# A change to a kernel

A Trainium2 kernel in Tile. Each change is traced through the code before it is run; then its result is given, and at the end why.

## The inputs

From the reference program:

~~~python
D_MODEL = 1024
BATCH = 1
SEQ = 256
DEPTH = 2
D_MIX = 1024
M_HEADS = 4
M_HEAD_DIM = 96
M_WIDTH = M_HEADS * M_HEAD_DIM
M_CHUNK = 128
CONV_WIDTH = 4
A_HEADS = 6
A_NOPE = 64
A_ROPE = 32
A_QK_DIM = A_NOPE + A_ROPE
A_V_DIM = 64
A_WIDTH = A_HEADS * A_V_DIM
A_Q_RANK = 256
A_KV_RANK = 128
ROPE_THETA = 10000.0
Q_BLOCK = 128
C_GROUPS = 4
C_GROUP_DIM = 64
C_WIDTH = C_GROUPS * C_GROUP_DIM
C_CHUNK = 128
IN_SIZES = (M_WIDTH, M_WIDTH, M_WIDTH, M_WIDTH, M_HEADS, M_HEADS,
            A_Q_RANK, A_KV_RANK, A_ROPE, C_WIDTH, C_WIDTH)
D_IN = 4 * M_WIDTH + 2 * M_HEADS + A_Q_RANK + A_KV_RANK + A_ROPE + 2 * C_WIDTH
N_GROUPS = 4
EXPERTS_PER_GROUP = 8
N_EXPERTS = N_GROUPS * EXPERTS_PER_GROUP
TOP_K = 2
D_EXPERT = 256
MOE_BLOCK = 256
EPS = 1e-6
DEPTH_2 = 1
HEAD_DIM = 64
N_HEADS_MOBA = 8
N_HEADS_SB = 8
WIDTH_MOBA = N_HEADS_MOBA * HEAD_DIM
WIDTH_SB = N_HEADS_SB * HEAD_DIM
MOBA_BLOCK = 256
MOBA_TOPK = 3
MOBA_Q_CHUNK = 16
SB_Q_BLOCK = 128
REL_BUCKETS = 32
def setup_inputs(seed=0):
    out = dict(first_inputs(seed))
    for name, value in second_inputs(seed + 1).items():
        if name != "x":
            out[name + "_2"] = value
    return out
def setup_inputs(seed=0):
    import zlib
    import numpy as np
    out = dict(_drawn_inputs(seed))
    spreads = {}
    factors = {'m_conv_b': 3.403,
     'a_q_norm': 4.251,
     'a_q_head_norm': 4.554,
     'a_k_head_norm': 3.703,
     'c_v_norm': 8.0,
     'mix_out_norm': 3.014,
     'ffn_norm': 2.776,
     'b_group': 7.808,
     'b_expert': 4.423,
     'norm_w_2': 8.0,
     'merge_gate_b_2': 41.656,
     'q_norm_w_2': 8.0,
     'k_norm_w_2': 8.0,
     'rel_bias_2': 5.98}
    for name, (base, spread) in spreads.items():
        noise = np.random.default_rng([zlib.crc32(name.encode()), seed]).standard_normal(out[name].shape)
        drawn = base * np.exp(spread * noise) if base else spread * noise
        out[name] = jnp.asarray(drawn.astype(out[name].dtype))
    for name, factor in factors.items():
        out[name] = (out[name] * factor).astype(out[name].dtype)
    return out
~~~

## The kernel

This version passes the check below. Parts that the changes do not touch are left out, as marked.

~~~python
import math
from contextlib import ExitStack
import numpy as np
import concourse.bass as bass
import concourse.tile as tile
from concourse import mybir
from concourse._compat import with_exitstack
F32 = mybir.dt.float32
F32R = mybir.dt.float32r
BF = mybir.dt.bfloat16
I32 = mybir.dt.int32
AF = mybir.ActivationFunctionType
OP = mybir.AluOpType
AX = mybir.AxisListType.X
PSUM = bass.MemoryType.PSUM
SP = mybir.EngineType.SP
L = 2
D = 1024
NEG = -1e30
EPS = 1e-6
NE = 32
STATIC = 8
WIDE = 12
SLOTS = 64
ROUNDS = [(64, [a, a + 1]) if a < WIDE else (32, list(range(a, a + 4))) for a in (0, 2, 12, 16, 4, 6, 20, 24, 8, 10, 28)]
NR = len(ROUNDS)
LOADS = (0, 1, 4, 2, 3, 5, 6, 7, 8, 9, 10)
LATE = [e for r in ROUNDS[-2:] for e in r[1]]
N8 = dict(w=5, hi=2, lo=2, h=2, a=6, b=3, y=1, x=1)
N2 = dict(a=2, b=3, c=5)
NPS = dict(acc=4, a=2, b=2)
EARLY = (6, 8, 10)
W_IN_CHUNKS = (256, 256, 256, 256, 200, 192, 192, 96, 256, 256, 256)
W_IN_OFF = [0]
for _c in W_IN_CHUNKS:
    W_IN_OFF.append(W_IN_OFF[-1] + _c)
VC = dict(attn=0, ffn=8, mix=16, conv_w=24, conv_b=56, gate=64, aq=66, akv=68, qh=69, kh=70, bs=71)
NVC = 75
RC = dict(qr=0, kr=32, cv=64, bias=320)
NRC = 356
ORDER2 = (0, 1, 2, 3, 4, 5, 8, 9, 10, 11, 12, 13, 6, 7, 14, 15, 16, 17, 18, 19, 20, 21, 22, 23)
CC = {}
_o = 0
for _n, _w in (("ident", 128), ("le", 128), ("iota", 64), ("place", 1), ("place32", 1), ("desc8", 8), ("desc4", 4), ("neg_gt", 128),
               ("neg_lt", 128), ("neg_ge", 128), ("lt", 128), ("tri", 128), ("bucket", 384), ("freq", 16)):
    CC[_n] = (_o, _o + _w)
    _o += _w
NCC = _o
NKEEP = CC["neg_gt"][0]
V2 = dict(norm=0, gb=8, qn=24, kn=25, rel=26)
NV2 = 34
def consts_array():
    c = np.zeros((128, NCC), np.float32)
    def put(n, a):
        lo, hi = CC[n]
        c[:a.shape[0], lo:hi] = a
    p = np.arange(128)[:, None]
    f = np.arange(128)[None, :]
    put("ident", (p == f).astype(np.float32))
    put("neg_gt", np.where(p > f, NEG, 0).astype(np.float32))
# ... lines 61 to 77 left out
    put("place32", p % 32 + 1.0)
    put("desc8", np.broadcast_to(8 - np.arange(8, dtype=np.float32), (128, 8)))
    put("desc4", np.broadcast_to(4 - np.arange(4, dtype=np.float32), (128, 4)))
    e = np.arange(0, 32, 2, dtype=np.float32) / np.float32(32)
    inv = np.float32(1.0) / np.power(np.float32(10000.0), e).astype(np.float32)
# ... lines 83 to 85 left out
def block_kernel(ctx: ExitStack, tc: tile.TileContext, A, out):
    nc = tc.nc
    cp = ctx.enter_context(tc.tile_pool(name="consts", bufs=1))
    bp = ctx.enter_context(tc.tile_pool(name="big", bufs=1))
    sp = ctx.enter_context(tc.tile_pool(name="small", bufs=2))
    pp = ctx.enter_context(tc.tile_pool(name="psum", bufs=4, space=PSUM))
    dp = ctx.enter_context(tc.tile_pool(name="dram", bufs=1, space=bass.MemoryType.DRAM))
    def shaped(v, shape):
        if len(shape) == 3:
            return v.rearrange("p (a b) -> p a b", a=shape[1])
        if len(shape) == 4:
            return v.rearrange("p (a b c) -> p a b c", a=shape[1], b=shape[2])
        return v
    def big(tag, shape, dt=F32, name="b8"):
        n = int(np.prod(shape[1:]))
        assert n <= 2048
        t = bp.tile([128, 2048], dt, name=name, tag=f"b8_{tag}", bufs=N8[tag])
        return shaped(t[:, :n], shape)
    def bigs(tag, *shapes):
        t = bp.tile([128, 2048], F32, name="b8", tag=f"b8_{tag}", bufs=N8[tag])
        o, r = 0, []
        for sh in shapes:
            n = int(np.prod(sh[1:]))
            r.append(shaped(t[:, o:o + n], sh))
            o += n
        assert o <= 2048
        return r
    def mid(tag, shape, dt=F32, name="m2"):
        n = int(np.prod(shape[1:]))
        assert n <= 512
        t = bp.tile([128, 512], dt, name=name, tag=f"m2_{tag}", bufs=N2[tag])
        return shaped(t[:, :n], shape)
    shared = dict(cum="row", slotT="rb", o1="kr", o2="krs", rest="ka_", t8="kb_", slot="krr", wg="cos_qr", lg="sin_qr", lb="cos_kr", ab="sin_kr",
                  key0="ang", key1="kk", sk="qsc", idm="sqk2", perm="ka_", permb="gc", slotp="krs")
    def small(shape, dt=F32, name="t", bufs=1):
        return sp.tile(shape, dt, name=name, tag=shared.get(name, name), bufs=bufs)
    def mm(tag):
        return pp.tile([128, 512], F32, name="mm", tag=f"ps_{tag}", bufs=NPS[tag])
    def acc():
        return mm("acc")
    queue, loaded, nxt, lent = [], {}, [0], [False]
    order, expert = [], {}
    free = ["w"] * N8["w"]
    def late(key, tag):
        return tag in ("x", "hi", "lo") and key[2] in LATE
    def pump():
        while nxt[0] < len(queue):
            key, ap = queue[nxt[0]]
# ... lines 134 to 136 left out
            if not fit:
                break
            tag = max(fit, key=lambda t: t != "w")
            free.remove(tag)
            t = bp.tile([128, 2048], F32, name="w", tag=f"b8_{tag}", bufs=N8[tag])
            if callable(ap):
                ap = ap()
            for part in (slice(0, 1024), slice(1024, 2048)) if nxt[0] == 0 else (slice(0, ap.shape[1]),):
                nc.sync.dma_start(t[:, part], ap[:, part])
            loaded[key] = t[:, :ap.shape[1]], tag
            nxt[0] += 1
    def reclaim():
        free[:] = [t for t in free if t == "w"]
        lent[0] = False
    def lend(tag, n):
        lent[0] = True
        free.extend([tag] * n)
        pump()
    def take(key):
        return loaded[key][0]
    def done(*keys):
        for k in keys:
            t = loaded.pop(k)[1]
            if t == "w" or lent[0]:
                free.append(t)
        pump()
    def following(l):
        if l < L:
            return ("in", l, 0), A["w_in"][l][:, :8 * W_IN_OFF[1]]
        return ("in2", ORDER2[0]), A["w_in_2"][ORDER2[0]]
    def chunk_of(l, e, c):
        def ap():
            if e not in expert:
                expert[e] = nc.values_load(order[0][0:1, e - STATIC:e - STATIC + 1], engines=[SP], min_val=1,
                                           max_val=NE - STATIC)
            return A["w_e"][l, bass.ds(expert[e] + (STATIC - 1), 1), c].rearrange("e p n -> p (e n)")
        return (("e", l, e, c), A["w_e"][l, e, c] if e < STATIC else ap)
    for l in range(L):
        ex = []
        rounds = [ROUNDS[i][1] for i in LOADS]
        for now, before in zip(rounds + [[]], [[]] + rounds):
# ... lines 178 to 199 left out
    def split(w):
        n = w.shape[1]
        hi = big("hi", [128, n], F32R, name="whi")
        lo = big("lo", [128, n], F32R, name="wlo")
        for s_ in (slice(0, n // 2), slice(n // 2, n)):
            nc.scalar.activation(hi[:, s_], w[:, s_], AF.Copy)
            nc.vector.tensor_sub(lo[:, s_], w[:, s_], hi[:, s_].bitcast(F32))
        return hi, lo
    def bc(ap, axis, n):
        sh = list(ap.shape)
        sh.insert(axis, n)
        return ap.unsqueeze(axis).to_broadcast(sh)
    eng_i = [0]
    def copy(o, i):
        eng_i[0] ^= 1
        if eng_i[0]:
            nc.scalar.activation(o, i, AF.Copy)
        else:
            nc.vector.tensor_copy(o, i)
    def copy_scaled(o, i, s):
        eng_i[0] ^= 1
        if eng_i[0]:
            nc.scalar.activation(o, i, AF.Identity, bias=0.0, scale=s)
        else:
            nc.vector.tensor_scalar(o, i, s, None, op0=OP.mult)
    def load_row(l):
        t = small([128, NRC], name="row", bufs=1)
        (nc.scalar if l else nc.sync).dma_start(t, A["row"][l:l + 1, :].to_broadcast([128, NRC]))
        row.append(t)
    C = cp.tile([128, NKEEP], F32, name="C")
    nc.scalar.dma_start(C[:, :128], A["consts"][:, :128])
# ... lines 231 to 233 left out
    vec = [cp.tile([128, NVC], F32, name=f"vec{l}") for l in range(L)]
    nc.scalar.dma_start(vec[0], A["vec"][0])
    C0 = big("b", [128, NCC - NKEEP], name="C0")
    pos_i = cp.tile([128, 2], I32, name="pos_i")
    pump()
    v2 = cp.tile([128, NV2], F32, name="v2")
    nc.sync.dma_start(C0, A["consts"][:, NKEEP:])
    nc.sync.dma_start(pos_i, A["pos"].rearrange("(j p) -> p j", p=128))
    row = []
    load_row(0)
    nc.sync.dma_start(C[:, 128:], A["consts"][:, 128:NKEEP])
    nc.sync.dma_start(vec[1], A["vec"][1])
    nc.sync.dma_start(v2, A["vec2"])
    def cc(n):
        a, b = CC[n]
        return C[:, a:b] if b <= NKEEP else C0[:, a - NKEEP:b - NKEEP]
    ident = cc("ident")
    bfc = {n: cp.tile([128, 128], BF, name=f"bf_{n}") for n in ("ident", "neg_gt", "neg_lt", "neg_ge", "lt")}
    ones = cp.tile([128, 1], F32, name="ones")
    nc.vector.memset(ones, 1.0)
    nident = cp.tile([128, 4], F32, name="nident")
    nc.vector.tensor_scalar(nident[96:100], ident[96:100, 96:100], -1.0, None, op0=OP.mult)
    ones_bf = cp.tile([128, 1], BF, name="ones_bf")
    nc.vector.memset(ones_bf, 1.0)
    def rsqrt(v):
        n = v.shape[1]
        c = (3.0 / 8) ** 0.2
        y, t = small([128, 24], name="rs_y", bufs=2)[:, :n], small([128, 24], name="rs_t", bufs=2)[:, :n]
        nc.vector.tensor_scalar(y.bitcast(I32), v.bitcast(I32), -0.5, 1597463007.0, op0=OP.mult, op1=OP.add)
        nc.vector.scalar_tensor_tensor(t, y, -0.5 * c, y, op0=OP.mult, op1=OP.mult)
        nc.vector.tensor_mul(t, t, v)
        nc.vector.scalar_tensor_tensor(y, t, 1.5 * c, y, op0=OP.add, op1=OP.mult)
        nc.vector.tensor_mul(t, y, y)
        nc.vector.tensor_mul(t, t, v)
        nc.vector.scalar_tensor_tensor(t, t, -2.251600503921509, t, op0=OP.add, op1=OP.mult)
        nc.vector.scalar_tensor_tensor(v, t, 2.2813665866851807, y, op0=OP.add, op1=OP.mult)
    def rsq(v, scale=1.0, eps=EPS):
        nc.vector.tensor_scalar(v, v, scale, eps, op0=OP.mult, op1=OP.add)
        rsqrt(v)
    dwide = dp.tile([128, 8, 384], F32, name="dwide")
    def bias_lines():
        relx = cp.tile([33, 8], F32, name="relx")
        nc.vector.tensor_copy(relx[:32], v2[:32, V2["rel"]:V2["rel"] + 8])
        nc.vector.memset(relx[32:33], 1.0)
        ps = mm("b")
        nc.tensor.matmul(ps[:8, :384], relx, cc("bucket")[:33], start=True, stop=True)
        line = mid("b", [128, 384], name="line")[:8]
        nc.vector.tensor_copy(line, ps[:8, :384])
        dline = dp.tile([8, 384], F32, name="dline")
        nc.scalar.dma_start(dline, line)
        nc.scalar.dma_start(dwide, bass.AP(tensor=dline.tensor, offset=dline.offset, ap=[[0, 128], [384, 8], [1, 384]]))
    sinT = cp.tile([128, 2, 16], F32, name="sinT")
    cosT = cp.tile([128, 2, 16], F32, name="cosT")
    def rope_tables():
        posf = cp.tile([128, 2], F32, name="posf")
# ... lines 289 to 293 left out
        BIG = 1.5 * 2.0 ** 23
# ... lines 295 to 306 left out
    def warm(n):
        ps = mm("b")
        for _ in range(n):
            nc.tensor.matmul(ps, ones_bf.to_broadcast([128, 128]), ones_bf.to_broadcast([128, 512]), start=True, stop=True)
    def add_x(po, scale=None):
        for n in range(2):
            for j in range(2):
                xa = x[:, j, n * 512:(n + 1) * 512]
                if scale is None:
                    nc.vector.tensor_add(xa, xa, po[j][n])
                else:
                    nc.vector.scalar_tensor_tensor(xa, po[j][n], scale, xa, op0=OP.mult, op1=OP.add)
    def square(s4, j, n):
        junk = mid("a", [128, 512], name="junk")
        nc.scalar.activation(junk, x[:, j, n * 512:(n + 1) * 512], AF.Square, scale=1.0 / 32,
                             accum_out=s4[:, j, n:n + 1])
    def norm(s4):
        r = small([128, 2], name="rx", bufs=2)
        nc.vector.scalar_tensor_tensor(r, s4[:, :, 0], EPS, s4[:, :, 1], op0=OP.add, op1=OP.add)
        rsqrt(r)
        return r
    def norm_stats():
        s4 = small([128, 2, 2], name="ss4")
        for n in range(2):
            for j in range(2):
                square(s4, j, n)
        return norm(s4)
    def across(r):
        ps = mm("b")
        for j in range(2):
            nc.tensor.matmul(ps[:, j * 128:(j + 1) * 128], r[:, j:j + 1].to_broadcast([128, 128]), ident, start=True,
                             stop=True)
        rb = small([128, 256], name="rb", bufs=1)
        nc.vector.tensor_copy(rb, ps[:, :256])
        return rb
    def transpose_x(gain):
        hT, lT = big("h", [128, 8, 256], F32R, name="hT"), big("h", [128, 8, 256], F32R, name="lT")
        for k2 in range(4):
            ps = mm("ab"[k2 % 2]).rearrange("p (a b) -> p a b", a=2)
            for a in range(2):
                k = 2 * k2 + a
                for j in range(2):
                    nc.tensor.transpose(ps[:, a, j * 128:(j + 1) * 128], x[:, j, k * 128:(k + 1) * 128], ident)
                hilo(hT[:, k], lT[:, k], ps[:, a], gain[:, k:k + 1])
        return hT, lT
    def hilo(h, l, src, scale):
        nc.scalar.activation(h, src, AF.Identity, bias=0.0, scale=scale)
        nc.vector.scalar_tensor_tensor(l, src, scale, h.bitcast(F32), op0=OP.mult, op1=OP.subtract)
    def mm3(ps, st, mv, first, last):
        nc.tensor.matmul(ps, st[0], mv[0], start=first, stop=False)
        nc.tensor.matmul(ps, st[0], mv[1], start=False, stop=False)
        nc.tensor.matmul(ps, st[1], mv[0], start=False, stop=last)
    def chan(ps, hT, w, c0, n, na=2, K=8):
        for k in range(K):
            for a in range(na):
                mm3(ps[:n, a], [t[:, k, c0 + a * n:c0 + (a + 1) * n] for t in w], [t[:, k] for t in hT],
                    k == 0 and a == 0, k == K - 1 and a == na - 1)
    def tokm(ps, hT, w, n, K=8):
        for k in range(K):
            for j in range(2):
                mm3(ps[:, j], [t[:, k, j * 128:(j + 1) * 128] for t in hT], [t[:, k, :n] for t in w],
                    k == 0 and j == 0, k == K - 1 and j == 1)
    ready = {}
    def prepare(key):
        if key not in ready:
            ready[key] = split(take(key))
            done(key)
    def chunks(key, k):
        prepare(key)
        i = split_keys.index(key) + 1
        if i < len(split_keys) and split_keys[i] in loaded and split_keys[i][:2] == key[:2]:
            prepare(split_keys[i])
        return [t.rearrange("p (k c) -> p k c", k=k) for t in ready.pop(key)]
    def mixer(l):
        if l:
            load_row(l)
        V, R = vec[l], row[l]
        def vc(n, w=1, lo=0, hi=128):
            return V[lo:hi, VC[n]:VC[n] + w]
        def win(i):
            return chunks(("in", l, i), 8)
# ... lines 388 to 397 left out
        rb = across(r)
# ... lines 399 to 462 left out
        kr = small([128, 2, 32], name="kr", bufs=1)
# ... lines 464 to 474 left out
        krs = small([128, 2, 32], name="krs", bufs=1)
# ... lines 476 to 492 left out
        ka_ = small([128, 2, 32], name="ka_", bufs=1)
        kb_ = small([128, 2, 32], name="kb_", bufs=1)
        krr = small([128, 2, 32], name="krr", bufs=1)
# ... lines 496 to 505 left out
        for src, dst, g in ((q.rearrange("p j (h c) -> p j h c", h=6), qT, "qh"), (kf, kT, "kh")):
# ... lines 507 to 518 left out
        for h3 in range(2):
            hs = range(3 * h3, 3 * h3 + 3)
            P = big("a", [128, 3, 384], name="P")
# ... lines 522 to 544 left out
            PT = big("a", [128, 3, 384], name="PT")
# ... lines 546 to 552 left out
        for j in range(2):
            ps = mm("a")[:, :384].rearrange("p (a b) -> p a b", a=6)
            for h in range(6):
                PT = PTs[h // 3][:, h % 3]
# ... lines 557 to 618 left out
        with tc.high_priority(offset=200):
            G = slice(96, 100)
# ... lines 621 to 630 left out
            nc.vector.tensor_tensor_scan(M[G], u[G], u[G], 0.0, op0=OP.max, op1=OP.max)
            nc.vector.scalar_tensor_tensor(bm[G], M[G], -1.0, g1[G], op0=OP.mult, op1=OP.subtract)
            pg = mm("b")
            for i, t in enumerate((u, bm)):
                for j in range(2):
                    nc.tensor.transpose(pg[:, (2 * i + j) * 4:(2 * i + j) * 4 + 4], t[G, j * 128:(j + 1) * 128],
                                        ident[G, 96:100])
            gc = small([128, 2, 2, 4], name="gc")
            nc.vector.tensor_copy(gc.rearrange("p i j h -> p (i j h)"), pg[:, :16])
            nc.scalar.activation(gc[:, 1], gc[:, 1], AF.Exp)
            nc.vector.tensor_scalar(gc[:, 1], gc[:, 1], 1e18, None, op0=OP.min)
        with tc.high_priority(offset=40):
            cw, cb = V[:, VC["conv_w"]:VC["conv_w"] + 32].rearrange("p (t j) -> p t j", t=8), vc("conv_b", 8)
            cv_ = big("b", [128, 8, 256], name="conv")
            for t in (1, 5, 0, 4, 2, 6, 3, 7):
                if t % 4 == 0:
                    nc.vector.tensor_scalar(cv_[:96, t], cx[:96, t], cw[:96, t, 3:4], cb[:96, t:t + 1], op0=OP.mult, op1=OP.add)
                else:
                    nc.scalar.activation(cv_[:96, t], cx[:96, t], AF.Identity, bias=cb[:96, t:t + 1],
                                         scale=cw[:96, t, 3:4])
# ... lines 651 to 657 left out
        with tc.high_priority(offset=200):
# ... lines 659 to 661 left out
            for h2 in range(2):
                Wm = mid("b", [128, 2, 256], name="Wm")
                pw = mm("b").rearrange("p (a b) -> p a b", a=2)
                for a in range(2):
                    h = 2 * h2 + a
                    nc.tensor.matmul(pw[:, a], sel[h], M[G], start=True, stop=False)
                    nc.tensor.matmul(pw[:, a, 0:128], bfc["ident"], bfc["neg_gt"], start=False, stop=True)
                    nc.scalar.activation(Wm[:, a], pw[:, a], AF.Exp, bias=gc[:, 0, 0, h:h + 1])
                pS = mm("b").rearrange("p (a b) -> p a b", a=2)
                for a in range(2):
# ... lines 672 to 677 left out
            for h in range(4):
                nc.tensor.matmul(pw[:, h], sel[h], M[G, 128:256], start=True, stop=False)
                nc.tensor.matmul(pw[:, h], bfc["ident"], bfc["neg_gt"], start=False, stop=True)
                nc.scalar.activation(Wb[:, h], pw[:, h], AF.Exp, bias=gc[:, 0, 1, h:h + 1])
                nc.tensor.matmul(pS[:, h], cv_[:96, 4 + h, 128:256], cv_[:96, h, 128:256], start=True, stop=True)
            nc.vector.scalar_tensor_tensor(PTb, pS, kscale, Wb, op0=OP.mult, op1=OP.mult)
        eng_i[0] = 1
        va_, mo = bigs("b", [128, 2, 388], [128, 2, 384])
        va = va_.rearrange("p j (h c) -> p j h c", h=4)
        nc.gpsimd.memset(va[:, :, :, 96:97], 1.0)
        for i in range(3):
            w = win(8 + i)
            ps = acc().rearrange("p (a b) -> p a b", a=2)
            tokm(ps, hT, w, 256)
            nv = 192 if i < 2 else 0
            for j in range(2):
                if nv:
# ... lines 695 to 700 left out
        for j in range(2):
# ... lines 702 to 707 left out
            nc.vector.tensor_copy(d_, ps[:, :, 96])
            nc.vector.scalar_tensor_tensor(d_, d_, -1.0, d_, op0=OP.mult, op1=OP.max)
            nc.vector.tensor_max(d_, d_, gc[:, 1, j])
            nc.vector.scalar_tensor_tensor(tm[:, j].rearrange("p (a b) -> p a b", a=4),
# ... lines 712 to 714 left out
        nc.scalar.activation(sqm, tm8, AF.Square, scale=96.0 ** -0.5)
        nc.vector.tensor_reduce(ssm, sqm, AX, OP.add)
        nc.vector.tensor_mul(dm, dm, dm)
        nc.vector.scalar_tensor_tensor(ssm, dm, 4 * EPS, ssm, op0=OP.mult, op1=OP.add)
# ... lines 719 to 724 left out
        order = (3, 4, 5, 6, 7, 0, 1, 2)
        mg = vc("mix", 8)
        lend("a", N8["a"] - 1)
        po = [[acc() for n in range(2)] for j in range(2)]
        r_ = Router(l)
        lend("b", N8["b"] - 2)
        def product(i, j, n):
            mm3(po[j][n], [t[:, order[i], j * 128:(j + 1) * 128] for t in (yh, yl)],
                [t[:, i % 2, n * 512:(n + 1) * 512] for t in wo], i == 0, i == 7)
        for i, k in enumerate(order):
            ps = mm("ab"[i % 2])
            for j in range(2):
                nc.tensor.transpose(ps[:, j * 128:(j + 1) * 128], y[:, j, k * 128:(k + 1) * 128], ident)
            hilo(yh[:, k], yl[:, k], ps[:, :256], mg[:, k:k + 1])
            if i % 2 == 0:
                wo = chunks(("out", l, i // 2), 2)
# ... lines 741 to 753 left out
    class Router:
        def __init__(self, l):
            self.l = l
            self.rw = mid("c", [128, 8, 36], name="rw")
            nc.scalar.dma_start(self.rw, A["w_r"][l].rearrange("p (k c) -> p k c", k=8))
            g = vec[l][:, VC["ffn"]:VC["ffn"] + 8]
            nc.vector.tensor_mul(self.rw, self.rw, bc(g, 2, 36))
            self.xT = big("a", [128, 8, 256], name="xT")
            self.xh = big("b", [128, 2, D], F32R, name="xh")
            self.xl = big("b", [128, 2, D], F32R, name="xl")
            self.s4 = small([128, 2, 2], name="ss4")
        def tokens(self, j, n):
# ... lines 766 to 773 left out
            if n:
                nc.scalar.activation(xT, ps, AF.Copy)
            else:
                nc.vector.tensor_copy(xT, ps)
            if n:
                for k in range(8):
                    nc.tensor.matmul(self.pl[:, j * 36:(j + 1) * 36], self.xT[:, k, j * 128:(j + 1) * 128], self.rw[:, k],
                                     start=k == 0, stop=k == 7)
            xh, xl = (t[:, j, n * 512:(n + 1) * 512] for t in (self.xh, self.xl))
            nc.scalar.activation(xh, xa, AF.Copy)
            nc.vector.tensor_sub(xl, xa, xh.bitcast(F32))
        def route(self):
            l, xh, xl, pt = self.l, self.xh, self.xl, self.pl
            R = row[l]
            warm(26)
            r = norm(self.s4)
            rh, r2 = small([128, 2], name="r_h"), small([128, 2], name="r_2")
            nc.gpsimd.tensor_scalar(rh, r, 0.5, None, op0=OP.mult)
            nc.gpsimd.tensor_tensor(r2, rh, r, op=OP.mult)
            lend("a", 1)
            t1 = lambda shape, name, dt=F32: small(shape, dt, name=name, bufs=1)
            lg, lb = t1([128, 2, 36], "lg"), t1([128, 2, 36], "lb")
            nc.vector.tensor_mul(lg, pt[:, :72].rearrange("p (j c) -> p j c", j=2), bc(r, 2, 36))
            nc.vector.tensor_add(lb, lg, bc(R[:, RC["bias"]:RC["bias"] + 36], 1, 2))
            e0 = lb[:, :, 4:36].rearrange("p j (g i) -> p j g i", g=4)
            desc4, desc8 = cc("desc4"), cc("desc8")
            m8, mg_ = t1([128, 2, 4], "m8"), t1([128, 2], "mg")
            o1, o2, rest = (t1([128, 2, 4, 8], n) for n in ("o1", "o2", "rest"))
            ohg = t1([128, 2, 4], "ohg")
            def first(dst, vals, m, desc, lead):
                n = vals.shape[-1]
                nc.vector.tensor_reduce(m, vals, AX, OP.max)
                yield
                nc.vector.tensor_tensor(dst, vals, bc(m, lead, n), op=OP.is_equal)
                yield
                d = bc(desc, 1, 2)
                for j in range(2):
                    nc.vector.tensor_mul(dst[:, j], dst[:, j], bc(desc, 1, 4) if lead == 3 else desc)
                yield
                nc.vector.tensor_reduce(m, dst, AX, OP.max)
                yield
                nc.vector.tensor_tensor(dst, dst, bc(m, lead, n), op=OP.is_equal)
                yield
            def experts_of_groups():
                yield from first(o1, e0, m8, desc8, 3)
                nc.vector.scalar_tensor_tensor(rest.rearrange("p j g i -> p j (g i)"), o1.rearrange("p j g i -> p j (g i)"),
                                               -3e38, lb[:, :, 4:36], op0=OP.mult, op1=OP.add)
                yield
                yield from first(o2, rest, m8, desc8, 3)
            chains = [experts_of_groups(), first(ohg, lb[:, :, 0:4], mg_, desc4, 2)]
            while chains:
                for c in list(chains):
                    try:
                        next(c)
                    except StopIteration:
                        chains.remove(c)
            gb_ = bc(ohg, 3, 8)
            nc.vector.tensor_mul(o1, o1, gb_)
            nc.vector.tensor_mul(o2, o2, gb_)
            a1, a2 = (t.rearrange("p j g i -> p j (g i)") for t in (o1, o2))
            ab = t1([128, 2, 32], "ab", BF)
            nc.vector.tensor_add(ab, a1, a2)
            pr = mm("b")
            nc.tensor.matmul(pr[:, 0:32], bfc["lt"], ab[:, 0], start=True, stop=True)
            nc.tensor.matmul(pr[:, 32:64], ones_bf.to_broadcast([128, 128]), ab[:, 0], start=True, stop=False)
            nc.tensor.matmul(pr[:, 32:64], bfc["lt"], ab[:, 1], start=False, stop=True)
            nc.tensor.matmul(pr[:, 64:96], ones_bf.to_broadcast([128, 128]), ab[:, 0], start=True, stop=False)
            nc.tensor.matmul(pr[:, 64:96], ones_bf.to_broadcast([128, 128]), ab[:, 1], start=False, stop=True)
            slot = t1([128, 2, 32], "slot")
            nc.vector.scalar_tensor_tensor(slot, pr[:, :64].rearrange("p (j e) -> p j e", j=2), 1.0, ab,
                                           op0=OP.add, op1=OP.mult)
            P = one_hot(0, slot)
            nd = NE - STATIC
            k0, k1 = t1([128, nd], "key0"), t1([128, nd], "key1")
            sk = t1([128, nd], "sk")
            nc.vector.scalar_tensor_tensor(k0, pr[:, 64 + STATIC:96], 32.0, cc("iota")[:, :nd], op0=OP.mult, op1=OP.add)
            src = k0
            for i in range(0, nd, 8):
                nc.vector.max(sk[:, i:i + 8], src)
                if i + 8 < nd:
                    nc.vector.match_replace(k1, sk[:, i:i + 8], src, -1.0)
                    src = k1
            idm = t1([128, nd], "idm", I32)
            nc.vector.tensor_copy(idm, sk)
            nc.vector.tensor_scalar(idm, idm, 31, None, op0=OP.bitwise_and)
            mc, mci = t1([128, 3], "mc"), t1([1, 1], "mci", I32)
            nc.vector.tensor_reduce(mc[:, 0:1], pr[:, 64:64 + STATIC], AX, OP.max)
            nc.vector.tensor_scalar(mc[:, 0:1], mc[:, 0:1], 32.0, 31.0, op0=OP.mult, op1=OP.add)
            nc.vector.tensor_copy(mc[:, 1:2], sk[:, 0:1])
            nc.vector.tensor_scalar(mc[:, 2:3], sk[:, WIDE - STATIC:WIDE - STATIC + 1], 1024.0, None, op0=OP.add)
            nc.vector.tensor_reduce(mc[:, 0:1], mc, AX, OP.max)
            nc.vector.tensor_copy(mci, mc[0:1, 0:1])
            gm, gs, gp, m12, cf = (t1([128, 2], n) for n in ("gm", "gs", "gp", "m12", "cf"))
            gex, s12 = t1([128, 2, 4], "gex"), t1([128, 2, 2], "s12")
            nc.vector.tensor_reduce(gm, lg[:, :, 0:4], AX, OP.max)
            nc.vector.tensor_sub(gex, lg[:, :, 0:4], bc(gm, 2, 4))
            nc.scalar.activation(gex, gex, AF.Exp)
            nc.vector.tensor_reduce(gs, gex, AX, OP.add)
            nc.vector.tensor_mul(gex, gex, ohg)
            nc.vector.tensor_reduce(gp, gex, AX, OP.add)
            for i, t in enumerate((a1, a2)):
                t8 = small([128, 2, 32], name="t8", bufs=1)
                nc.vector.tensor_mul(t8, t, lg[:, :, 4:36])
                nc.vector.tensor_reduce(s12[:, :, i], t8, AX, OP.add)
            nc.vector.tensor_reduce(m12, s12, AX, OP.max)
            nc.vector.tensor_sub(s12, s12, bc(m12, 2, 2))
            nc.scalar.activation(s12, s12, AF.Exp)
            nc.vector.tensor_reduce(cf, s12, AX, OP.add)
            nc.vector.tensor_mul(cf, cf, gs)
            nc.vector.reciprocal(cf, cf)
            nc.vector.tensor_mul(cf, cf, gp)
            nc.vector.tensor_mul(s12, s12, bc(cf, 2, 2))
            nc.vector.tensor_mul(s12, s12, bc(r2, 2, 2))
            wg = t1([128, 2, 32], "wg")
            for j in range(2):
                nc.vector.tensor_scalar(wg[:, j], a1[:, j], s12[:, j, 0:1], None, op0=OP.mult)
                nc.vector.scalar_tensor_tensor(wg[:, j], a2[:, j], s12[:, j, 1:2], wg[:, j], op0=OP.mult, op1=OP.add)
            whl = t1([128, 2, NR, 10], "whl", F32R)
            rb_ = bc(rh, 2, NR)
            nc.gpsimd.tensor_copy(whl[:, :, :, 0], rb_)
            nc.gpsimd.tensor_tensor(whl[:, :, :, 1], rb_, whl[:, :, :, 0].bitcast(F32), op=OP.subtract)
            weights_of(whl, wg, 0)
            perm = t1([NE, NE], "perm")
            nc.vector.tensor_copy(perm[:, :STATIC], ident[:NE, :STATIC])
            nc.vector.tensor_scalar(perm[:, STATIC:], idm[:NE], float(STATIC), cc("place")[:NE], op0=OP.add,
                                    op1=OP.is_equal)
            permb = t1([NE, NE], "permb", BF)
            nc.vector.tensor_copy(permb, perm)
            order[:] = [idm]
            expert.clear()
            lend("hi", N8["hi"])
            lend("lo", N8["lo"])
            lend("x", 1)
            return xh, xl, whl, slot, wg, (perm, permb, k0, sk), P, mci
    def weights_of(whl, w, *pairs):
        for q in pairs:
            rounds = ROUNDS[2 * q:2 * q + 2]
            places = sum((r[1] for r in rounds), [])
            n, m = len(rounds[0][1]), len(rounds)
            v = w[:, :, places[0]:places[-1] + 1].rearrange("p j (i e) -> p j i e", e=n)
            o = whl[:, :, 2 * q:2 * q + m]
            nc.vector.tensor_copy(o[:, :, :, 2:2 + 2 * n:2], v)
            nc.vector.tensor_sub(o[:, :, :, 3:2 + 2 * n:2], v, o[:, :, :, 2:2 + 2 * n:2].bitcast(F32))
    def one_hot(q, by):
        rounds = ROUNDS[2 * q:2 * q + 2]
        n, places = rounds[0][0], sum((r[1] for r in rounds), [])
        P = mid("c", [128, 2, 128 * len(rounds)], F32R, name="P")
        for j in range(2):
            nc.vector.tensor_tensor(P[:, j].rearrange("p (e s) -> p e s", e=len(places)),
                                    bc(cc("iota")[:, :n], 1, len(places)),
                                    bc(by[:, j, places[0]:places[-1] + 1], 2, n), op=OP.is_equal)
        return P
    def experts(l, xh, xl, whl, slot, wg, perms, P0, mci):
# ... lines 927 to 931 left out
        X = big("h", [128, 8, 256], name="X")
        yhl = big("h", [128, 2, 2, 512], F32R, name="yhl")
        def onehot(q):
            Ps[q] = one_hot(q, slot if ROUNDS[2 * q][1][0] < STATIC else slots[0])
        def gates(q):
            P = Ps[q]
# ... lines 938 to 952 left out
        def gather(q, k2s=range(4)):
            P = Ps[q]
            n = P.shape[2]
            for k2 in k2s:
                ps = mm("a").rearrange("p (a b) -> p a b", a=2)
# ... lines 958 to 966 left out
        def keys(i):
            return [[("e", l, e, c) for c in range(3)] for e in ROUNDS[i][1]]
# ... lines 969 to 986 left out
        def turn(i):
# ... lines 988 to 990 left out
            for c in range(2):
                nc.tensor.transpose(pT[:, c * 128:(c + 1) * 128], h[:, c * 128:(c + 1) * 128], ident)
            by = slots[1] if places[-1] < STATIC else slots[2]
            for a, e in enumerate(places):
                nc.tensor.matmul(pT[w * a:w * a + w, 256:], bfc["ident"][:NE, e:e + 1].to_broadcast([NE, w]), by,
                                 start=True, stop=True)
            hT = mid("b", [128, 256], name="ehT")
            nc.scalar.activation(hT, pT[:, :256], AF.Copy)
            PT = mid("c", [128, 256], F32R, name="ePT")
            nc.vector.tensor_scalar(PT, pT[:, 256:], cc("place" if w == 64 else "place32"), None, op0=OP.is_equal)
            hs[i] = hT, PT
        def outp(i, between):
# ... lines 1003 to 1005 left out
            for n in range(2):
                py = mm("ab"[n])
                for c in range(2):
                    for a in range(len(kk_)):
# ... lines 1010 to 1018 left out
        def combine(i, n):
            PT = hs[i][1]
            for t in range(2):
                for j in range(2):
                    nc.tensor.matmul(po[j][n], PT[:, j * 128:(j + 1) * 128], yhl[:, n, t],
                                     start=i == 0 and t == 0, stop=i == NR - 1 and t == 1)
        def prepare_four(q, n):
            if n:
                gates(q)
            gather(q, (2 * n, 2 * n + 1))
        slotT = small([NE, 2, 256], BF, name="slotT")
        slots = [None, slotT[:, 0], slotT[:, 1]]
        pt = mm("b")
        for j in range(2):
            nc.tensor.transpose(pt[:NE, j * 128:(j + 1) * 128], slot[:, j], ident)
        nc.scalar.activation(slots[1], pt[:NE, :256], AF.Copy)
        warm(3)
        prepare_four(0, 0)
        prepare_four(0, 1)
        def arrange_places():
            ps = mm("a")
            for j in range(2):
                nc.tensor.matmul(ps[:, j * NE:(j + 1) * NE], slots[1][:, j * 128:(j + 1) * 128], permb, start=True,
                                 stop=True)
            slots[0] = small([128, 2, NE], name="slotp")
            nc.vector.tensor_copy(slots[0].rearrange("p j e -> p (j e)"), ps[:, :2 * NE])
            ps = mm("a")
            nc.tensor.matmul(ps[:NE, :256], permb, slots[1], start=True, stop=True)
            nc.scalar.activation(slots[2], ps[:NE, :256], AF.Copy)
        def arrange_weights():
            pt = mm("a")
            for j in range(2):
                nc.tensor.transpose(pt[:NE, j * 128:(j + 1) * 128], wg[:, j], ident)
            wgT = mid("b", [128, 256], name="wgT")[:NE]
            nc.scalar.activation(wgT, pt[:NE, :256], AF.Copy)
            ps = mm("a")
            for j in range(2):
                nc.tensor.matmul(ps[:, j * NE:(j + 1) * NE], wgT[:, j * 128:(j + 1) * 128], perm, start=True, stop=True)
            weights_of(whl, ps[:, :2 * NE].rearrange("p (j e) -> p j e", j=2), *range(1, (NR + 1) // 2))
# ... lines 1058 to 1064 left out
            def mid_way():
                if i > 1:
                    combine(i - 2, 1)
                if i:
                    turn(i - 1)
                (arrange_places, arrange_weights, lambda: None)[min(i, 2)]()
# ... lines 1071 to 1088 left out
    def overflow(l, xh, xl, whl, slot, wg, key, sk, most):
        g = vec[l][:, VC["ffn"]:VC["ffn"] + 8]
        with tc.If(most > SLOTS * 32 + 31, label=f"fits{l}"):
# ... lines 1092 to 1103 left out
            per = dp.tile([NE, 128, 6], F32, name=f"per{l}")
            nc.sync.dma_start(per.rearrange("e p c -> p e c"), pk)
            with tc.For_i(0, NE, 1) as e:
# ... lines 1107 to 1116 left out
                for part in range(256 // SLOTS):
                    if part:
                        nc.vector.tensor_scalar(c6[:, 0:2], c6[:, 0:2], -float(SLOTS), None, op0=OP.add)
                    P = mid("c", [128, 2, SLOTS], F32R, name="Px")
# ... lines 1121 to 1128 left out
                    X = mid("b", [128, 8, SLOTS], name="Xx")
# ... lines 1130 to 1152 left out
                    PT = mid("c", [128, 256], F32R, name="PTx")[:SLOTS]
# ... lines 1154 to 1171 left out
    def moe(l, *routed):
        experts(l, *routed)
        order.clear()
    def second():
# ... lines 1176 to 1179 left out
        rb = across(r)
# ... lines 1181 to 1184 left out
        def win2(i):
            return chunks(("in2", i), 8)
        qs = small([128, 2], name="qs", bufs=1)
        nc.vector.tensor_scalar(qs[:, 0:1], v2[:, V2["qn"]:V2["qn"] + 1], 0.125, None, op0=OP.mult)
        nc.vector.tensor_copy(qs[:, 1:2], v2[:, V2["kn"]:V2["kn"] + 1])
        def tok512(i, dst):
            for c in range(2):
                w = win2(i + c)
                ps = acc().rearrange("p (a b) -> p a b", a=2)
                tokm(ps, hT, w, 256)
                for j in range(2):
                    copy_scaled(dst[:, j, c * 256:(c + 1) * 256], ps[:, j], r[:, j:j + 1])
# ... lines 1197 to 1219 left out
        cum = small([128, 2, 128], F32R, name="cum")
        nc.vector.tensor_copy(cum, masks[:, 1:3])
        tri_r, neg_r = cum[:, 0], cum[:, 1]
        def plain(i, dst, scale=1.0):
            for c in range(2):
                w = win2(i + c)
                ps = acc().rearrange("p (a b) -> p a b", a=2)
                chan(ps, hT, w, 0, 128)
                nc.vector.scalar_tensor_tensor(dst[:, 2 * c:2 * c + 2], ps, scale, rb2, op0=OP.mult, op1=OP.mult)
# ... lines 1229 to 1233 left out
        with tc.high_priority(offset=200):
            oa, ob = bigs("a", [128, 4, 256], [128, 4, 256])
            for h2 in range(4):
                po = mm("a")
                for a in range(2):
# ... lines 1239 to 1243 left out
                    S = mid("c", [128, 384], name="S2")
# ... lines 1245 to 1259 left out
                    PT = mid("b", [128, 384], name="PT2")
# ... lines 1261 to 1362 left out
            def product(a, j, n):
                k = 2 * i + a
                mm3(po[j][n], [t[:, k, j * 128:(j + 1) * 128] for t in (yh, yl)],
                    [t[:, a, n * 512:(n + 1) * 512] for t in w], k == 0, k == 7)
# ... lines 1367 to 1384 left out
def pack(I):
    f = lambda a: np.asarray(a)
    c = np.ascontiguousarray
    A = {"consts": consts_array()}
    A["x"] = c(f(I["x"])[0])
    A["pos"] = c(f(I["positions"])[0])
    def kp(w):
        return w.reshape(-1, 128, w.shape[1]).transpose(1, 0, 2)
    w_in = f(I["w_in"])
    mq, mk, mv, mo, mi, mf, cq, ckv, kr, cu, cv = (
        slice(a, b) for a, b in ((0, 384), (384, 768), (768, 1152), (1152, 1536), (1536, 1540), (1540, 1544),
                                 (1544, 1800), (1800, 1928), (1928, 1960), (1960, 2216), (2216, 2472)))
# ... lines 1397 to 1404 left out
    W = np.empty((L, 128, 8 * 2472), np.float32)
# ... lines 1406 to 1427 left out
    row = np.zeros((L, NRC), np.float32)
    for l in range(L):
        def put(n, a, lo=0):
            vec[l][lo:lo + a.shape[0], VC[n]:VC[n] + a.shape[1]] = a
# ... lines 1432 to 1443 left out
        row[l] = np.concatenate([f(I["a_q_head_norm"])[l][64:], f(I["a_k_head_norm"])[l][64:], f(I["c_v_norm"])[l],
                                 f(I["b_group"])[l], f(I["b_expert"])[l]])
# ... lines 1446 to 1449 left out
    v2[:, V2["qn"]] = np.tile(f(I["q_norm_w_2"])[0], 2)
    v2[:, V2["kn"]] = np.tile(f(I["k_norm_w_2"])[0], 2)
# ... lines 1452 to 1458 left out
def kernel(**inputs):
# ... lines 1460 to 1464 left out
    A = {n[3:]: nc.dram_tensor(n, a.shape, mybir.dt.from_np(a.dtype), kind="ExternalInput").ap()
         for n, a in arrays.items()}
    out = nc.dram_tensor("out", (256, D), F32, kind="ExternalOutput").ap()
# ... lines 1468 to 1472 left out
~~~

## The check

Each version is built for the chip and then run in the instruction-level simulator with its race detector on. The run must end, and the outputs must be finite and agree with the reference within bounds. A version can fail by a data race, a semaphore race, a deadlock, NaN or inf, wrong values, a read of memory that it has not written, or a refusal by the build. The simulator fills memory that was never written with NaN and refuses most reads of bytes that still belong to an earlier tile. Tile gives a tile its slot at its first write; tiles of one tag take their slots in the order in which the code first writes them, while other ready work may be reordered; a deadlock over slots is found when the kernel is built.

## Change 1, to the kernel above

~~~diff
--- before.py
+++ after.py
@@ -115,7 +115,7 @@
         assert n <= 512
         t = bp.tile([128, 512], dt, name=name, tag=f"m2_{tag}", bufs=N2[tag])
         return shaped(t[:, :n], shape)
-    shared = dict(cum="row", slotT="rb", o1="kr", o2="krs", rest="ka_", t8="kb_", slot="krr", wg="cos_qr", lg="sin_qr", lb="cos_kr", ab="sin_kr",
+    shared = dict(cum="row", slotT="rb", vals="kr", rest="rb", topv="kb_", slot="krr", wg="cos_qr", lg="sin_qr", lb="cos_kr", ab="sin_kr",
                   key0="ang", key1="kk", sk="qsc", idm="sqk2", perm="ka_", permb="gc", slotp="krs")
     def small(shape, dt=F32, name="t", bufs=1):
         return sp.tile(shape, dt, name=name, tag=shared.get(name, name), bufs=bufs)
@@ -793,46 +793,29 @@
             lend("a", 1)
             t1 = lambda shape, name, dt=F32: small(shape, dt, name=name, bufs=1)
             lg, lb = t1([128, 2, 36], "lg"), t1([128, 2, 36], "lb")
+            vals, (top, two) = t1([128, 2, 38], "vals"), (lambda t: (t[:, 0], t[:, 1]))(t1([128, 2, 2, 8], "topv"))
+            nc.gpsimd.memset(vals[:, :, 32:], 3e38)
+            nc.gpsimd.memset(two[:, :, 2:], 3e38)
             nc.vector.tensor_mul(lg, pt[:, :72].rearrange("p (j c) -> p j c", j=2), bc(r, 2, 36))
             nc.vector.tensor_add(lb, lg, bc(R[:, RC["bias"]:RC["bias"] + 36], 1, 2))
-            e0 = lb[:, :, 4:36].rearrange("p j (g i) -> p j g i", g=4)
-            desc4, desc8 = cc("desc4"), cc("desc8")
-            m8, mg_ = t1([128, 2, 4], "m8"), t1([128, 2], "mg")
-            o1, o2, rest = (t1([128, 2, 4, 8], n) for n in ("o1", "o2", "rest"))
-            ohg = t1([128, 2, 4], "ohg")
-            def first(dst, vals, m, desc, lead):
-                n = vals.shape[-1]
-                nc.vector.tensor_reduce(m, vals, AX, OP.max)
-                yield
-                nc.vector.tensor_tensor(dst, vals, bc(m, lead, n), op=OP.is_equal)
-                yield
-                d = bc(desc, 1, 2)
-                for j in range(2):
-                    nc.vector.tensor_mul(dst[:, j], dst[:, j], bc(desc, 1, 4) if lead == 3 else desc)
-                yield
-                nc.vector.tensor_reduce(m, dst, AX, OP.max)
-                yield
-                nc.vector.tensor_tensor(dst, dst, bc(m, lead, n), op=OP.is_equal)
-                yield
-            def experts_of_groups():
-                yield from first(o1, e0, m8, desc8, 3)
-                nc.vector.scalar_tensor_tensor(rest.rearrange("p j g i -> p j (g i)"), o1.rearrange("p j g i -> p j (g i)"),
-                                               -3e38, lb[:, :, 4:36], op0=OP.mult, op1=OP.add)
-                yield
-                yield from first(o2, rest, m8, desc8, 3)
-            chains = [experts_of_groups(), first(ohg, lb[:, :, 0:4], mg_, desc4, 2)]
-            while chains:
-                for c in list(chains):
-                    try:
-                        next(c)
-                    except StopIteration:
-                        chains.remove(c)
-            gb_ = bc(ohg, 3, 8)
-            nc.vector.tensor_mul(o1, o1, gb_)
-            nc.vector.tensor_mul(o2, o2, gb_)
-            a1, a2 = (t.rearrange("p j g i -> p j (g i)") for t in (o1, o2))
+            desc4 = cc("desc4")
+            mg_, ohg = t1([128, 2], "mg"), t1([128, 2, 4], "ohg")
+            nc.vector.tensor_reduce(mg_, lb[:, :, 0:4], AX, OP.max)
+            nc.vector.tensor_tensor(ohg, lb[:, :, 0:4], bc(mg_, 2, 4), op=OP.is_equal)
+            nc.vector.tensor_mul(ohg, ohg, bc(desc4, 1, 2))
+            nc.vector.tensor_reduce(mg_, ohg, AX, OP.max)
+            for j in range(2):
+                nc.vector.tensor_scalar(ohg[:, j], ohg[:, j], mg_[:, j:j + 1], 0.5, op0=OP.is_equal, op1=OP.subtract)
+            nc.vector.scalar_tensor_tensor(vals[:, :, :32].rearrange("p j (g i) -> p j g i", g=4), bc(ohg, 3, 8), 6e38,
+                                           lb[:, :, 4:36].rearrange("p j (g i) -> p j g i", g=4), op0=OP.mult, op1=OP.min)
+            for j in range(2):
+                nc.vector.max(top[:, j], vals[:, j, :32])
+            nc.vector.tensor_copy(two[:, :, 0:2], top[:, :, 0:2])
+            rest = t1([128, 2, 38], "rest")
+            for j in range(2):
+                nc.vector.match_replace(rest[:, j], two[:, j], vals[:, j], -3.2e38)
             ab = t1([128, 2, 32], "ab", BF)
-            nc.vector.tensor_add(ab, a1, a2)
+            nc.vector.tensor_tensor(ab, rest[:, :, :32], vals[:, :, :32], op=OP.not_equal)
             pr = mm("b")
             nc.tensor.matmul(pr[:, 0:32], bfc["lt"], ab[:, 0], start=True, stop=True)
             nc.tensor.matmul(pr[:, 32:64], ones_bf.to_broadcast([128, 128]), ab[:, 0], start=True, stop=False)
@@ -864,30 +847,24 @@
             nc.vector.tensor_reduce(mc[:, 0:1], mc, AX, OP.max)
             nc.vector.tensor_copy(mci, mc[0:1, 0:1])
             gm, gs, gp, m12, cf = (t1([128, 2], n) for n in ("gm", "gs", "gp", "m12", "cf"))
-            gex, s12 = t1([128, 2, 4], "gex"), t1([128, 2, 2], "s12")
+            gex, wg = t1([128, 2, 4], "gex"), t1([128, 2, 32], "wg")
             nc.vector.tensor_reduce(gm, lg[:, :, 0:4], AX, OP.max)
             nc.vector.tensor_sub(gex, lg[:, :, 0:4], bc(gm, 2, 4))
             nc.scalar.activation(gex, gex, AF.Exp)
             nc.vector.tensor_reduce(gs, gex, AX, OP.add)
-            nc.vector.tensor_mul(gex, gex, ohg)
+            nc.vector.scalar_tensor_tensor(gex, ohg, 0.5, gex, op0=OP.add, op1=OP.mult)
             nc.vector.tensor_reduce(gp, gex, AX, OP.add)
-            for i, t in enumerate((a1, a2)):
-                t8 = small([128, 2, 32], name="t8", bufs=1)
-                nc.vector.tensor_mul(t8, t, lg[:, :, 4:36])
-                nc.vector.tensor_reduce(s12[:, :, i], t8, AX, OP.add)
-            nc.vector.tensor_reduce(m12, s12, AX, OP.max)
-            nc.vector.tensor_sub(s12, s12, bc(m12, 2, 2))
-            nc.scalar.activation(s12, s12, AF.Exp)
-            nc.vector.tensor_reduce(cf, s12, AX, OP.add)
+            nc.vector.tensor_mul(gp, gp, r2)
+            nc.vector.tensor_scalar(wg, ab, 1.0, 3e38, op0=OP.subtract, op1=OP.mult)
+            nc.vector.tensor_add(wg, wg, lg[:, :, 4:36])
+            nc.vector.tensor_reduce(m12, wg, AX, OP.max)
+            nc.vector.tensor_sub(wg, wg, bc(m12, 2, 32))
+            nc.scalar.activation(wg, wg, AF.Exp)
+            nc.vector.tensor_reduce(cf, wg, AX, OP.add)
             nc.vector.tensor_mul(cf, cf, gs)
             nc.vector.reciprocal(cf, cf)
             nc.vector.tensor_mul(cf, cf, gp)
-            nc.vector.tensor_mul(s12, s12, bc(cf, 2, 2))
-            nc.vector.tensor_mul(s12, s12, bc(r2, 2, 2))
-            wg = t1([128, 2, 32], "wg")
-            for j in range(2):
-                nc.vector.tensor_scalar(wg[:, j], a1[:, j], s12[:, j, 0:1], None, op0=OP.mult)
-                nc.vector.scalar_tensor_tensor(wg[:, j], a2[:, j], s12[:, j, 1:2], wg[:, j], op0=OP.mult, op1=OP.add)
+            nc.vector.tensor_mul(wg, wg, bc(cf, 2, 32))
             whl = t1([128, 2, NR, 10], "whl", F32R)
             rb_ = bc(rh, 2, NR)
             nc.gpsimd.tensor_copy(whl[:, :, :, 0], rb_)
~~~

### Trace

1. Hunks in order.
   - (a) The `shared` map: `vals` takes tag `kr`, `rest` moves from `ka_` to `rb`, `topv` takes `kb_`. `o1`, `o2` and `t8` go.
   - (b) Selection in `route`: new tiles `vals` [128,2,38] and `topv` [128,2,2,8], two GpSimd memsets, `ohg` held as ±0.5, a masked `vals`, `max`, `match_replace` into `rest` [128,2,38], and `ab` by `not_equal`.
   - (c) Weights: `s12`, `t8`, `a1`, `a2` go. `wg` becomes a masked softmax over 32 columns. `gp` is multiplied by `r2`. No PSUM tile is added, and semaphores are left to the framework.

2. Tag `kr`. The earlier tenant is the mixer's `kr` [128,2,32], 256 bytes. `vals` needs 2·38·4 = 304 bytes, 48 more before padding. `m8` (32 bytes) and `s12` (16 bytes) disappear, so growth is about nil. `vals` is first written by the memset in `route`, after the mixer's uses of `kr` in program order; its last read is the `not_equal`. The next tenant is the next layer's `kr`. No cycle.

3. Tag `rb`. Tenants in order: `rb` from `across(r)` in the mixer, then `rest` in `route`, then `slotT` in `experts`, then the next `rb`. `rest` takes 304 bytes of a slot of at least 256·4 = 1024. Its last reader is the `ab` instruction, which precedes `slotT`'s first write, `nc.scalar.activation(slots[1], ...)`. `rest` waits only on the readers of the mixer's `rb`, traced earlier. Some of those readers are in left-out lines, but the printed order gives no cycle.

4. Tags `kb_`, `krs` and `ka_`. `topv` is 128 bytes in a 256-byte slot. `slotp` alone now follows `krs`, and `perm` alone follows `ka_`. Each has one fewer tenant. Is any removed name read later? `o1`, `o2`, `a1`, `a2`, `s12` and `t8` do not occur in printed lines after the hunks, and `return xh, xl, whl, slot, wg, ...` names none of them.

5. Are all bytes written before being read? `top[:, j]` gets 8 values from `max`. `two[:, :, 0:2]` comes from the copy and `two[:, :, 2:]` from the memset, 8 in all. `vals` columns 0..31 come from the `scalar_tensor_tensor` and 32..37 from the memset, 38 in all. `rest[:, j]` is written whole by `match_replace`. The GpSimd-to-Vector order follows from tile dependencies.

6. `ohg` by hand. For group scores (0.2, 0.9, 0.1, 0.4), the first compare gives (0,1,0,0), times `desc4` (4,3,2,1) gives (0,3,0,0), and the maximum is 3. `is_equal` then `subtract` 0.5 gives (-0.5, 0.5, -0.5, -0.5). Tied groups resolve to the first, as before. For `gex`, `ohg + 0.5` restores 0 or 1.

7. The mask: `nc.vector.scalar_tensor_tensor(vals..., bc(ohg, 3, 8), 6e38, lb..., op0=OP.mult, op1=OP.min)`. The intended values are ±3e38. Does 6e38 exist as an operand? The Trainium skill, on DVE scalar operands, says an instruction immediate is fp32 whatever the other scalar's dtype, and VectorE computes in fp32. The largest fp32 is about 3.4028e38, so 6e38 rounds to +inf. Then:
   - the selected group gets 0.5·inf = inf, and min(inf, lb) = lb, finite;
   - the 24 columns of the other groups get -0.5·inf = -inf, and min(-inf, lb) = -inf.

   So 24 of the 32 values of every token, for both `j`, are written to `vals` as -inf. This holds on every schedule and for any data. The old multiplier, `-3e38`, was inside the range.

8. Does the -inf reach the results? `max` over 32 columns finds eight finite values, since the chosen group has 8 experts. `two` holds two of these and six 3e38. `match_replace` consumes the six against the padding columns 32..37 and puts -3.2e38 at the two winners. `rest` copies the -inf elsewhere. -inf `not_equal` -inf is 0, so `ab` has two ones per token. There is no 0·inf, because `ohg` is never 0. The arithmetic after `ab` is therefore correct, but -inf stands in `vals` and `rest` on the way.

9. Shape of the same instruction. The three operands are [128,2,4,8], three free dims. The printed uses of `scalar_tensor_tensor` elsewhere have at most two, and the replaced code flattened to `p j (g i)` although `e0` already held four dims. The Trainium skill says the three-pattern 3-D layout has no immediate, which hints that a form with an immediate carries fewer dims. Each operand does merge to two alone: the output and `lb` as j,(g i), and the broadcast as (j g),i. Whether the builder merges or refuses is not settled by printed lines; it remains a possible refusal.

10. `max`, `match_replace` and `not_equal`. `max` reads [128,32], at least eight columns. `match_replace` has the same argument form as the passing `k1` call, here with 38 columns and eight keys. `ab` is bf16 holding 0 and 1, both exact, as the matmuls on `bfc["lt"]` need. No accumulation is involved.

11. Weights. `(ab - 1)·3e38` is 0 or -3e38, finite. Adding `lg` leaves -3e38, and subtracting `m12`, a router score, does not overflow. `Exp` of it gives 0 and the winners give exp(s - m). `cf` is 1/(sum·gs)·gp with `gp` already times `r2`, the same product as the old cf·r2. `bc(m12, 2, 32)` and `bc(cf, 2, 32)` match [128,2,32]. This constant stays in range, unlike the one in step 7.

12. Order around `wg` and `ab`. `wg` (tag `cos_qr`) is written earlier than before but after the mixer. `ab` (tag `sin_kr`) is read longer, into `wg`, and its tag's next tenant is in the next layer. No race or cycle arises. `slot` and `key0` read `pr` unchanged.

13. Weighing. Slots, lifetimes, ties and softmax close. The certain fault is the immediate 6e38, beyond fp32, which writes -inf into `vals` in layer 0 on every schedule. Final outputs would stay finite, so the verdict depends on infinities on the way being counted. A refusal over the three free dims or over that immediate is the alternative. If the simulator held the immediate in wider precision, the version would pass. The forecast is an infinity met in `route`.

Verdict before the run: it produces NaN or inf (chance of passing: 35 in 100).

### Result

The version produced NaN or inf.

~~~text
NonfiniteError: vals_1660 has 3072 nonfinite elements, 75%
~~~

## Trying a fix

Step 7 found this fault. In `vals_1660`, the 3072 nonfinite elements are 24 masked columns on 128 partitions, 75% of the 4096 in one `vals[:, j, :32]`, as `max` reads. The repair must supply a multiplier within fp32 whose product with ±0.5 still dominates every score.

~~~diff
--- before.py
+++ after.py
@@ -807,5 +807,5 @@
             for j in range(2):
                 nc.vector.tensor_scalar(ohg[:, j], ohg[:, j], mg_[:, j:j + 1], 0.5, op0=OP.is_equal, op1=OP.subtract)
-            nc.vector.scalar_tensor_tensor(vals[:, :, :32].rearrange("p j (g i) -> p j g i", g=4), bc(ohg, 3, 8), 6e38,
+            nc.vector.scalar_tensor_tensor(vals[:, :, :32].rearrange("p j (g i) -> p j g i", g=4), bc(ohg, 3, 8), 3e38,
                                            lb[:, :, 4:36].rearrange("p j (g i) -> p j g i", g=4), op0=OP.mult, op1=OP.min)
             for j in range(2):
~~~

With 3e38 the products are ±1.5e38, so `min` keeps the chosen scores and writes a finite -1.5e38 elsewhere. That value differs from the 3e38 padding and from -3.2e38, so `match_replace` and `not_equal` still mark two experts. No tile, slot or instruction is added. The run got past the build, which settles the shape question. The remaining risk is a fault further on in the rewritten weights or in the `rb` and `kr` tags, and it looks small. Chance of passing: 88 in 100.

The patched version passed the check.

The pass confirms that finite mask values clear the report and that no second fault showed in this check; the patched version was not run on a chip. The patch cures the fault by keeping both products finite. It adds no order and gives up no part of the change. In the cause, "as `max` reads" is an inference: the message names the tile alone.

## Why change 1 failed

The deciding rule comes from the Trainium skill's account of DVE scalar operands: an instruction immediate is fp32, so the constant must itself fit, whatever it is multiplied by. Before the change, the masking of the first pick multiplied a 0 or 1 in `o1` by `-3e38`, which fits, and groups were masked by products with a 0 or 1 in `ohg`.

Harm on a chip is not settled: by the trace's arithmetic `ab` would come out right, but no chip run of the infinities is shown.

The trace in hindsight. Step 7 decided it, and the run bears it out.

The results settle two doubts. Step 13's wider-precision alternative is ruled out, since 0.5·6e38 = 3e38 would have been finite. Step 9's possible refusal over three free dims is also ruled out: the failing version was built, and the patched version passed with the same shapes.

Step 13's claim that the final outputs would stay finite was not tested, because the check stopped at `vals`. Step 3 rested partly on left-out readers of the mixer's `rb`; the passing run showed no fault there. The stated chance of 35 left much weight on a pass, although step 7 already held on every schedule.

To carry over. When an instruction takes a large immediate, for instance to turn a selector into a mask, check the immediate itself against the fp32 maximum of about 3.4028e38, not only the intended product.
